# Transformer encoder block with adaptive modulation, two attention branches, gated feed-forward

A Trainium2 kernel in Tile, and a series of changes to it. Each change is traced through the code, then its result is given.

The kernel runs one encoder block over 512 tokens of width 2048: projections, two attention branches with sigmoid gates, an output projection, and a gated feed-forward part. For most matrix products each fp32 operand is split into a high and a low F32R half (`split`, on ScalarE and VectorE), and the products accumulate in eight PSUM banks under the tags `mm`, `S`, `T` and `Y`. The second modulation is computed in the background: generators in `mods` multiply `ada2_w` blocks into `acc` on VectorE, and `row_sum`, `row_products` and `keep` reduce `acc` over partitions and store the result to DRAM. These follow-up steps sit in `soon` with a delay; an entry with delay d runs in the (d + 1)th `pump()` after it is queued, and `behind` keeps the splits, matmuls and copies of these three functions in program order. Pools with few slots per tag, such as `io` with three, tie this background work to the main loops.

## The inputs

The reference program's inputs, by name, type and shape:

~~~text
x: float32 [1, 512, 2048]
c: float32 [1, 2048]
w_ada: float32 [1, 2048, 12288]
b_ada: float32 [1, 12288]
norm1_w: float32 [1, 2048]
w_in: float32 [1, 2048, 8704]
q_norm_w: float32 [1, 128]
k_norm_w: float32 [1, 128]
nat_rpb: float32 [1, 8, 15, 31]
w_oa: float32 [1, 1024, 2048]
w_ob: float32 [1, 1024, 2048]
w_out: float32 [1, 2048, 2048]
norm2_w: float32 [1, 2048]
w_ffn_gate: float32 [1, 2048, 5632]
w_ffn_up: float32 [1, 2048, 5632]
w_ffn_down: float32 [1, 5632, 2048]
final_w: float32 [2048]
~~~

## The kernel

This version passes the check below. Parts that the changes do not touch are left out, as marked.

~~~python
import collections
import contextlib
import functools
import itertools
from contextlib import ExitStack
import numpy as np
import concourse.bass as bass
import concourse.tile as tile
from concourse import mybir
from concourse._compat import with_exitstack
from concourse.masks import make_identity
F32 = mybir.dt.float32
F32R = mybir.dt.float32r
AF = mybir.ActivationFunctionType
ALU = mybir.AluOpType
AX = mybir.AxisListType
P = 128
WARM = 12, 14
D = 2048
T = 512
NT = T // P
KT = D // P
HD = 128
GRID_W = 64
ROWS = T // GRID_W
WIN = 16
HALF = WIN // 2
DFF = 5632
FT = DFF // P
EPS = 1e-6
SCALE = HD ** -0.5
NEG = -1.0e30
QA, KA, VA, QB, KB, VB, GA, GB = 0, 1024, 1280, 1536, 2560, 3584, 4608, 6656
# ... lines 34 to 39 left out
def stream_order(n):
    return np.arange(T).reshape(T // n, 2, n // 2).transpose(0, 2, 1).reshape(T)
MERGED = stream_order(T // 2)
LAST = MERGED[MERGED]
# ... lines 44 to 84 left out
def encoder_block(ctx: ExitStack, tc, xp, xT, c, ada1_w, ada2_w, b_ada, norm1_w, w_in, q_norm_w, k_norm_w, bias,
                  w_oa, w_ob, w_out, norm2_w, w_gate, w_up, w_down, final_w, rope, out):
    nc = tc.nc
    V, S, G = nc.vector, nc.scalar, nc.gpsimd
    const = ctx.enter_context(tc.tile_pool(name="const", bufs=1))
    small = ctx.enter_context(tc.tile_pool(name="small", bufs=4))
    ps = ctx.enter_context(tc.tile_pool(name="ps", bufs=1, space=bass.MemoryType.PSUM))
    edge = ctx.enter_context(tc.tile_pool(name="edge", bufs=1, side="right"))
    edge.tile([P, 56], F32, name="edge")
    wp = tc.alloc_tile_pool(name="wp", bufs=3, side="right")
    io = tc.alloc_tile_pool(name="io", bufs=3, side="right")
    aside = tc.alloc_tile_pool(name="aside", bufs=2, side="right")
# ... lines 97 to 99 left out
    def more_buffers(raw, whl):
        wbufs["more"] = {"raw": raw, "whl": whl}
        taken.update({t: -1 - taken[t] for t in ("raw", "whl")})
    def buffer(tag, shape, dt, first, name=None):
# ... lines 104 to 106 left out
        return (wp if n < first else wq).tile(shape, dt, tag=tag, name=name or tag, bufs=first if n < first else more)
    def raw_tile(name="raw"):
        return buffer("raw", [P, 1024], F32, wbufs["raw"], name)
# ... lines 110 to 113 left out
    dram = ctx.enter_context(tc.tile_pool(name="dram", bufs=1, space=bass.MemoryType.DRAM))
    def bank(tag):
        return ps.tile([P, 512], F32, tag=tag, name=tag, bufs={"mm": 4, "S": 2, "T": 1, "Y": 1}[tag])
    const.tile([P, 16], F32, name="left_edge")
    ident = const.tile([P, P], F32, name="ident")
    make_identity(nc, ident)
    ones = const.tile([P, P], F32, name="ones")
# ... lines 121 to 123 left out
    def split(hi, lo, src, eng=V, pin=lambda ins: ins):
        with tc.issue_after(hold[0].ins) if hold else contextlib.nullcontext():
            high = pin(S.activation(hi, src, AF.Copy))
        with tc.issue_after(hold[1].ins) if hold else contextlib.nullcontext():
            latest[:] = [high, pin(eng.tensor_sub(lo, src, hi))]
    def pair(pool, tag, width, bufs):
        return (pool.tile([P, width], F32R, tag=tag + "h", name=tag + "h", bufs=bufs),
                pool.tile([P, width], F32R, tag=tag + "l", name=tag + "l", bufs=bufs))
# ... lines 132 to 159 left out
    def slot():
        pace["due"] = min(pace["due"] + pace["rate"], 1.5)
        if pace["due"] >= 1 and (fetched or mod["next"] < mod["end"]):
            pace["due"] -= 1
            advance(mods)
    def pump():
        due = [f for n, f in soon if n <= 0]
        soon[:] = [(n - 1, f) for n, f in soon if n > 0]
        for f in due:
            f()
        if later:
            later.pop(0)()
        advance(bg)
        slot()
    def finish():
        while fetched or mod["next"] < mod["end"]:
            advance(mods)
        pace["rate"] = 0.0
        flush()
    def flush():
        while bg or soon:
            pump()
    def advance(work):
        if work:
            try:
                next(work[0])
            except StopIteration:
                work.pop(0)
                advance(work)
    def form1(ws, c0, g, xs, banks, evac):
        nk = 8 // g
        n = len(xs)
        for k0 in range(0, n, nk):
            m = min(nk, n - k0)
# ... lines 194 to 206 left out
    def form2(w, c0, xs, evac, r0=0, tiles=range(NT), tags=("mm",) * NT):
        n = len(xs)
        banks = {i: bank(tags[i]) for i in tiles}
        for k0 in range(0, n, 2):
            m = min(2, n - k0)
            hi, lo = wsplit(w, r0 + k0, m, c0, 512)
            for kk in range(m):
                xh, xl = xs[k0 + kk]
                for i in tiles:
                    sl = slice(i * P, (i + 1) * P)
                    mm3(banks[i], xh[:, sl], xl[:, sl], hi[:, kk], lo[:, kk], k0 + kk == 0, k0 + kk == n - 1, 256)
                if kk == m // 2 - 1:
                    slot()
            pump()
        for i in tiles:
            evac(i, banks[i])
    root = []
    def rsqrt_mean(ssq, n, width, ms=None, t=None):
        ms = (small.tile([P, 24], F32, tag="ms", name="ms") if ms is None else ms)[:, :width]
        r = small.tile([P, 24], F32, tag="rr", name="rr")[:, :width]
        t = (small.tile([P, 24], F32, tag="rt", name="rt") if t is None else t)[:, :width]
        V.tensor_scalar(ms, ssq, 1.0 / n, EPS, op0=ALU.mult, op1=ALU.add)
        return inverse_root(ms, r, t)
    def inverse_root(ms, r=None, t=None):
        r = small.tile([P, 24], F32, tag="rr", name="rr")[:, :1] if r is None else r
        t = small.tile([P, 24], F32, tag="rt", name="rt")[:, :1] if t is None else t
# ... lines 233 to 240 left out
    def square(src, acc):
        junk = io.tile([P, 512], F32, tag="io", name="junk")
        S.activation(junk, src, AF.Square, accum_out=acc)
    def row_rstd(acc):
        ssq = small.tile([P, 1], F32, tag="ssq", name="ssq")
        V.reduce_sum(ssq, acc, axis=AX.X)
        return rsqrt_mean(ssq, D, 1)
    p_x = tc.alloc_tile_pool(name="p_x", bufs=1, side="right")
    vrow = io.tile([P, 512], F32, tag="io", name="vrow")[:112, :P]
# ... lines 250 to 255 left out
    silu = p_x.tile([P, 1], F32, name="silu")
    S.activation(silu, ones[:, 0:1], AF.Silu)
    zero = lambda: p_x.tile([P, 1], F32, tag="zero", name="zero", bufs=1)
# ... lines 259 to 262 left out
    vec = const.tile([P, 112], F32, name="vec")
    cact = const.tile([P, KT], F32, name="cact")
# ... lines 265 to 271 left out
    s1 = const.tile([P, KT], F32, name="s1")
    t1 = const.tile([P, KT], F32, name="t1")
    s2 = const.tile([P, KT], F32, name="s2")
    t2 = const.tile([P, KT], F32, name="t2")
    mod = {"pool": None, "queue": nc.gpsimd, "next": 0, "end": 0, "accs": 2, "loads": 3}
    fetched = collections.deque()
    behind = tc.keep_in_program_order
    def fetch():
        while mod["pool"] and len(fetched) < mod["loads"] and mod["next"] < mod["end"]:
            n = mod["next"] + {2: 32, 3: 32, 4: -32, 5: -32}.get(mod["next"] // KT, 0)
            w = mod["pool"].tile([P, 1024], F32, tag="mw", name="mw", bufs=mod["loads"])
            mod["queue"].dma_start(w, ada2_w[n * P:(n + 1) * P, :])
            fetched.append(w)
            mod["next"] += 1
    def ada_done(y, k0, n, s, b_s, nw, t, b_t):
        sl = slice(k0, k0 + n)
# ... lines 288 to 290 left out
    def ada_acc(bias, done):
        acc = mod["pool"].tile([P, 1024], F32, tag="acc", name="acc", bufs=mod["accs"])
        if bias is not None:
            G.memset(acc, 0.0)
            nc.gpsimd.dma_start(acc[0:1, :], b_ada[:, bias:bias + 1024])
        for k in range(KT):
            fetch()
            part = fetched.popleft()
            if k == 0 and bias is None:
                behind(V.tensor_scalar(acc, part, cact[:, k:k + 1], None, op0=ALU.mult))
            else:
                behind(V.scalar_tensor_tensor(acc, part, cact[:, k:k + 1], acc, op0=ALU.mult, op1=ALU.add))
            fetch()
            if k == KT - 1:
                done(acc)
            yield
    ones_r = const.tile([P, P], F32R, name="ones_r")
    V.tensor_copy(ones_r, ones)
    def row_sum(acc, q, tag, dst, then=None):
        few = mod["loads"] == 1
        hl = [io.tile([P, 512], F32R, tag="io", name="acc" + t) if few else
              mod["pool"].tile([P, 512], F32R, tag="acc" + t, name="acc" + t, bufs=1) for t in "hl"]
        split(*hl, acc[:, q * 512:(q + 1) * 512], pin=behind)
        soon.append((1 if few else 2, lambda: row_products(hl, tag, dst, then)))
    def row_products(hl, tag, dst, then):
        y = bank(tag)
        for n, t in enumerate(hl):
            behind(nc.tensor.matmul(y, ones_r, t, start=n == 0, stop=n == 1))
        def keep():
            o = io.tile([P, 512], F32, tag="io", name="ada_o")
            behind(V.tensor_copy(o[0:1, :], y[0:1, :]))
            nc.gpsimd.dma_start(dst, o[0:1, :])
            if then:
                then()
        soon.append((1 if mod["loads"] == 1 else 2, keep))
    def ada_mod(k0, to):
        halves = [dram.tile([1, 512], F32, name=f"md{k0}{q}") for q in range(2)]
        def columns():
            y = io.tile([P, 512], F32, tag="io", name="ada_c")[:, :8]
            for q in range(2):
                nc.gpsimd.dma_start(y[:, 4 * q:4 * q + 4], halves[q].rearrange("o (k p) -> p (o k)", p=P))
            soon.append((2, lambda: ada_done(y, k0, 4, *to)))
        def done(acc):
            soon.append((1, functools.partial(row_sum, acc, 0, "Y", halves[0])))
            soon.append((4, functools.partial(row_sum, acc, 1, "Y", halves[1], lambda: soon.append((1, columns)))))
        return ada_acc(None, done)
    def ada_gate(col, dst, tags):
        return ada_acc(col, lambda acc: soon.extend((1 + q * (4 if mod["loads"] == 1 else 1),
                                                     functools.partial(row_sum, acc, q, tags[q], dst[q])) for q in range(2)))
    def rows(dst, src):
        for q in range(4):
            nc.gpsimd.dma_start(dst[:, q * 512:(q + 1) * 512], src[q].partition_broadcast(P).rearrange("p o d -> p (o d)"))
    p_h = tc.alloc_tile_pool(name="p_h", bufs=1, side="left")
    p_q = tc.alloc_tile_pool(name="p_q", bufs=1, side="left")
    st = lambda dt: p_q.tile([P, 512], dt, tag="st", name="st", bufs=2 * NT)
    q_acc = [st(F32) for _ in range(NT)]
    rp = p_q.tile([P, NT, 2, HD], F32, name="rp")
    g_acc = [p_x.tile([P, T], F32, name=f"g_acc{j}") for j in range(12)]
    xnT = [p_h.tile([P, T], F32, tag=f"h{k}l", name=f"xnT{k}") for k in range(KT)]
    sums = [p_x.tile([P, T], F32, name=f"sq_sum{e}") for e in range(2)]
    addends = list(sums)
    for k in range(KT):
        nc.sync.dma_start(xnT[k], xT[k * P:(k + 1) * P, :])
        if k < 2:
            S.activation(sums[k], xnT[k], AF.Square)
            continue
        sq = p_x.tile([P, T], F32, tag="sq", name="sq", bufs=5)
# ... lines 358 to 365 left out
    turn = itertools.cycle("SST")
    def wide(b, col, i):
        return nc.tensor.matmul(b[:, i * P:(i + 1) * P], col.to_broadcast([P, P]), ident, start=i == 0, stop=i == NT - 1,
                                skip_group_check=True)
    call = p_x.tile([P, D], F32, name="call")
# ... lines 371 to 389 left out
    def token_rstd():
        with tc.high_priority():
# ... lines 392 to 398 left out
            r = rsqrt_mean(ssq[:, :NT], D, NT, *(p_x.tile([P, 24], F32, tag=t, name=t, bufs=1) for t in ("first", "second")))
# ... lines 400 to 402 left out
            rw = p_x.tile([P, T], F32, name="rw")
            spread.append(S.activation(rw, rb, AF.Copy))
        return rw
    sg_a = [dram.tile([P, T], F32, name=f"sga{j}") for j in range(KT)]
    sg_b = [dram.tile([P, T], F32, name=f"sgb{j}") for j in range(KT)]
    kv_b = [bank("mm") for _ in range(NT)]
    hT = []
    sn = const.tile([P, KT], F32, name="sn")
    V.scalar_tensor_tensor(sn, b_sc1, 1.0, n1, op0=ALU.add, op1=ALU.mult)
    def ada1_part(k, j, y):
        raw = p_x.tile([P, D], F32, tag="raw", name="raw", bufs=3)
# ... lines 414 to 420 left out
    def ada1(k):
        y = small.tile([P, 2], F32, tag="ada_y", name="ada_y")
        ada1_part(k, 0, y[:, 0:1])
        with tc.issue_after(scaled(k).ins) if k < 4 else contextlib.nullcontext():
            ada1_part(k, 1, y[:, 1:2])
    hfs, scales = {}, {}
    def scaled(k):
        hfs[k] = io.tile([P, T], F32, tag="io", name="hf")
# ... lines 429 to 440 left out
    A_ENDS, B_ENDS = (0, 1, 2, 4, 8, 12, 16), (0, 2, 6, 10, 14, 16)
    GROUPS = ((QA, q_acc, A_ENDS), (GA, g_acc[:4], A_ENDS), (GA + 512, g_acc[4:8], B_ENDS), (GA + 1024, g_acc[8:], B_ENDS))
    halves = bank("Y")
    first_scale = []
    def ada1_halves(j):
        half = D // 2
        raw = p_x.tile([P, D], F32, tag="raw", name="raw", bufs=3)
        nc.sync.dma_start(raw, ada1_w[j * P:(j + 1) * P, :])
        y = small.tile([P, 2], F32, tag="ada_y", name="ada_y")
# ... lines 450 to 472 left out
    for k1 in range(1, KT + 1):
# ... lines 474 to 492 left out
        for c0, accs, ends in GROUPS:
# ... lines 494 to 497 left out
            for k in range(a0, k1, 2):
                m = min(2, k1 - k)
                hi, lo = wsplit(w_in, k, m, c0, 512)
                ws.update({k + e: (hi[:, e], lo[:, e]) for e in range(m)})
            for i, acc in enumerate(accs):
                sl = slice(i * P, (i + 1) * P)
                b = bank(next(turn))
                for k in range(a0, k1):
                    (wh, wl), (hh, hl) = ws[k], hT[k]
                    if accs is q_acc:
                        mm3(b, hh[:, sl], hl[:, sl], wh, wl, k == a0, k == k1 - 1, 256)
                    else:
                        mm3(b, wh[:, sl], wl[:, sl], hh, hl, k == a0, k == k1 - 1, 256)
                if a0 == 0:
                    S.activation(acc, b, AF.Copy)
                else:
                    V.tensor_add(acc, acc, b)
        if k1 < KT:
            ada1(k1)
    for j in range(12):
        nc.sync.dma_start(sg_a[j], g_acc[j])
    p_x.release()
    def keep_gate(dst):
        def evac(w, j, b):
            o = aside.tile([P, T], F32, tag="go", name="go")
            S.activation(o, b, AF.Sigmoid)
            nc.scalar.dma_start(dst[j], o)
        return evac
    def gates(dst, base, j0, j1):
        for j in range(j0, j1, 2):
            form1([w_in], base + j * P, 2, hT, [[bank("mm"), bank("mm")]], keep_gate(dst[j:]))
    def half(t, n=2):
        return t.rearrange("p (a q n) -> p a q n", q=2, n=256) if n == 2 else t.rearrange("p (q n) -> p q n", q=2)
    ORDER = (1, 2, 3, 5, 6, 7, 4)
    LATE = (1, 5, 6, 7, 4, 2, 3)
    HALVES = (1,), (2, 3), (5, 6), (7, 4)
    BANK = {1: "mm", 2: "mm", 3: "mm", 5: "mm", 6: "S", 7: "S", 4: "Y"}
    FIRST = {1: "S", 2: "S", 3: "Y", 5: "T", 6: "mm", 7: "mm", 4: "mm"}
# ... lines 536 to 542 left out
    def form_pool(name, side):
        return tc.alloc_tile_pool(name=name, bufs=1, side=side, reuse_waits="tile")
# ... lines 545 to 552 left out
    def wforms(w, k0, c0, turned=False, late=False):
        rt = []
        for a in range(2):
            raw, r3 = unit(w, k0 + 2 * a, 2, c0, 512)
            rt.append((raw, r3[:, :, :256], r3[:, :, 256:]))
        (_, b11, b12), (r1, b21, b22) = rt
        ta = wq.tile([P, 1024], F32, tag="ta", name="ta", bufs=2)
        tb = wq.tile([P, 1024], F32, tag="tb", name="tb", bufs=1)
        t1, t2_ = (half(ta)[:, a] for a in range(2))
        t3, t4 = (half(tb)[:, a] for a in range(2))
        V.tensor_sub(t1, b12, b11)
        V.tensor_sub(t2_, b22, t1)
        V.tensor_sub(t3, b22, b12)
        last_sum[:] = [V.tensor_sub(t4, *((b21, t2_) if turned else (t2_, b21))).ins]
        hl = [wtiles() for _ in range(4)]
        col = lambda e: lambda t: t.rearrange("p (q n) -> p q n", q=2)[:, :, e * 256:(e + 1) * 256]
        blk = lambda e: lambda t: half(t)[:, e]
        g0 = [t[:, :512].rearrange("p (q n) -> p q n", q=2) for t in hl[0]]
        parts = (b11, (lambda t: t,)), (r1, (col(0), col(1))), (ta, (blk(0), blk(1))), (tb, (blk(0), blk(1)))
        turn = (0, 2, 3, 1) if late else range(4)
        return split7([parts[n] for n in turn], [g0] + hl[1:], [HALVES[n] for n in turn])
    def xsums(s, sa=None, sb=None):
        sa = sa or wq.tile([P, 1024], F32, tag="ta", name="sa", bufs=2)
        sb = sb or wq.tile([P, 1024], F32, tag="tb", name="sb", bufs=1)
        (a11, a21), (a12, a22) = ([feature(s, a, t) for t in range(2)] for a in range(2))
        sa0, sa1, sb0, sb1 = (quarter(w, n) for w in (sa, sb) for n in range(2))
        V.tensor_add(sa0, a21, a22)
        V.tensor_sub(sa1, sa0, a11)
        V.tensor_sub(sb1, a12, sa1)
        V.tensor_sub(sb0, a11, a21)
        return sa, sb
    put_off = []
    def xforms(pool, s, sa, sb):
        blk = lambda w, n: w[:, n * 512:(n + 1) * 512].rearrange("p (q n) -> p q n", q=2)
        x56, x3 = pair(pool, "x56", 1024, 1), pair(pool, "x3", 512, 1)
# ... lines 588 to 601 left out
    def group7(wsrc, xs, order, dst, first_group=False, by_tokens=False):
# ... lines 603 to 630 left out
        with tc.high_priority():
            p1 = io.tile([P, 512], F32, tag="io", name="p1").rearrange("p (c n) -> p c n", c=2)
# ... lines 633 to 645 left out
    p_a = tc.alloc_tile_pool(name="p_a", bufs=1, side="right")
    behind(nc.sync.dma_start(rp, rope.rearrange("p (i s d) -> p i s d", i=NT, s=2)))
    nw = {}
    for nm, w in (("q", q_norm_w), ("k", k_norm_w)):
        nw[nm] = small.tile([P, HD], F32, tag=f"nw{nm}", name=f"nw{nm}", bufs=1)
        nc.sync.dma_start(nw[nm], w.partition_broadcast(P).rearrange("p o d -> p (o d)"))
    def head_ssq(src, nh, acc):
        for h in range(nh):
            junk = io.tile([P, 512], F32, tag="io", name="junk")[:, :HD]
            S.activation(junk, src[:, h * HD:(h + 1) * HD], AF.Square, accum_out=acc[:, h:h + 1])
    def norm_rope(src, nh, i, r, w, dst):
# ... lines 657 to 659 left out
        a, b, rot = (p_a.tile([P, 512], F32, tag="rt", name="rt", bufs=3) for _ in range(3))
# ... lines 661 to 673 left out
    def rstds(srcs, nh):
        ssq = small.tile([P, 16], F32, tag="ssq16", name="ssq16")[:, :NT * nh]
# ... lines 676 to 678 left out
        return [r[:, nh * i:nh * i + nh] for i in range(NT)]
    def normed(srcs, nh, w, dst):
        rs = rstds(srcs, nh)
        for i, r in enumerate(rs):
            norm_rope(srcs[i], nh, i, r, w, dst)
            yield
    def values():
        for i in range(NT):
            v = st(F32R)
            vA.append((v[:, :256], v[:, 256:]))
            split(*vA[i], kv[i][:, 256:])
            if i % 2:
                yield
    vA = []
    q = pair(p_a, "q", 4 * T, 1)
    bg.extend([normed(kv, 2, nw["k"], kT), normed(q_acc, 4, nw["q"], q), values()])
    q1 = [st(F32) for _ in range(NT)]
    form2(w_in, QA + 512, hT, lambda i, b: S.activation(q1[i], b, AF.Copy))
    flush()
    y_d = [dram.tile([P, T], F32, name=f"y{h}") for h in range(16)]
    def keep_y(h, yb):
        o = aside.tile([P, T], F32, tag="y", name="yo")
        S.activation(o.rearrange("p (h e i) -> p h e i", e=2, i=P), apart(yb), AF.Copy)
        nc.scalar.dma_start(y_d[h], o)
    def softmax(pool, src, scale, w, bufs=2):
        mx = small.tile([P, 1], F32, tag="mx", name="mx")
        V.reduce_max(mx, src, axis=AX.X)
        V.tensor_scalar(mx, mx, -scale, None, op0=ALU.mult)
        e = pool.tile([P, 512], F32, tag="e", name="e", bufs=bufs)[:, :w]
        sm = small.tile([P, 1], F32, tag="sm", name="sm")
        S.activation(e.rearrange("p (e i) -> p e i", e=2), src.rearrange("p (i e) -> p e i", e=2), AF.Exp, bias=mx, scale=scale,
                     accum_out=sm)
        rs = small.tile([P, 1], F32, tag="rs", name="rs")
# ... lines 712 to 714 left out
    def att_a(h, q, j, kv):
        kh, kl = (t[:, kv * T:(kv + 1) * T] for t in kT)
        vs = slice(kv * HD, (kv + 1) * HD)
        pts = []
        for i in range(NT):
            if i % 2 == 0:
                pts.append(pair(p_a, "pt", 2 * T, 3))
            sl = slice(j * T + i * P, j * T + (i + 1) * P)
            sc = bank("S")
            mm3(sc, q[0][:, sl], q[1][:, sl], kh, kl, True, True, T)
            e = softmax(p_a, sc, SCALE, T)
            tp = bank("T")
            for k in range(NT):
                nc.tensor.transpose(tp[:, k * P:(k + 1) * P], e[:, k * P:(k + 1) * P], ident)
            hi, lo = (t.rearrange("p (k q) -> p k q", k=NT)[:, :, i % 2 * P:(i % 2 + 1) * P] for t in pts[-1])
            split(hi, lo, tp.rearrange("p (k q) -> p k q", k=NT))
        yb = bank("Y")
        for n, pt in enumerate(pts):
            ys = yb[:, n * 256:(n + 1) * 256]
            for k in range(NT):
                ks = slice(k * 256, (k + 1) * 256)
                mm3(ys, vA[k][0][:, vs], vA[k][1][:, vs], pt[0][:, ks], pt[1][:, ks], k == 0, k == NT - 1, 256)
        keep_y(h, yb)
    for h in range(4):
        att_a(h, q, h, 0)
    q = pair(p_a, "q", 4 * T, 1)
    bg.append(normed(q1, 4, nw["q"], q))
    gates(sg_a, GA, 12, 16)
    flush()
    for h in range(4):
        att_a(4 + h, q, h, 1)
    p_a.release()
    p_q.release()
    p_o = []
    quarters = lambda t: t.rearrange("p (a t q n) -> p a t q n", a=2, t=2, q=2)
    class Cut:
        def __init__(self, tiles, t):
            self.tiles, self.t0 = tiles, t * 256
        def __getitem__(self, ix):
            c = ix[2] if len(ix) > 2 else slice(0, 256)
            return self.tiles[ix[1]][:, self.t0 + c.start:self.t0 + c.stop]
    hs, whole = [], []
    def whole_features(s):
        if s == 0:
            p_o.append(tc.alloc_tile_pool(name="p_o", bufs=1, side="right", reuse_waits="tile"))
        f = (p_o[0].tile([P, 2048], F32, tag="c", name="hc", bufs=1) if s != 1 else
             p_o[0].tile([P, 2048 + 64], F32, tag="whl", name="hw", bufs=1)[:, :2048])
# ... lines 762 to 764 left out
    def feature_forms(s):
        v = whole[s].rearrange("p (a q t n) -> p a q t n", a=2, q=2, t=2)
        a11, a21, a12, a22 = v[:, 0, :, 0], v[:, 0, :, 1], v[:, 1, :, 0], v[:, 1, :, 1]
        sa = p_o[0].tile([P, 1024], F32, tag="ta", name="sa", bufs=2)
        sb = p_o[0].tile([P, 1024], F32, tag="tb", name="sb", bufs=1)
# ... lines 770 to 783 left out
    FORMS = [None, None, wf(0), wf(1), ff(0), wf(2), ff(1), ff(2), wf(3), ff(3)]
# ... lines 785 to 788 left out
    v_d = [dram.tile([P, NT, 512], F32, name=f"vd{hh}") for hh in range(2)]
    def result():
        return wq.tile([P, 2048], F32, tag="c", name="c", bufs=1)
    def gates7(n):
        c = []
        def dst():
            c.append(result())
            v = quarters(c[0])
            return (v[:, 0, 0], v[:, 1, 0]), (v[:, 0, 1], v[:, 1, 1])
        group7(lambda s: wforms(w_in, 4 * s, GB + n * 512), hs, range(4), dst)
        S.activation(c[0], c[0], AF.Sigmoid)
        for f in range(4):
            nc.scalar.dma_start(sg_b[4 * n + f].rearrange("p (t n) -> p t n", t=2), quarters(c[0])[:, f // 2, :, f % 2])
# ... lines 802 to 806 left out
    for n in range(1, 4):
        gates7(n)
    for hh in range(2):
        values7(hh)
    wq.release()
    wq = None
    more_buffers(0, 0)
    p_w = tc.alloc_tile_pool(name="p_w", bufs=1, side="right")
    mod.update(pool=p_w, end=64)
    g1_d, g2_d = ([dram.tile([1, 512], F32, name=f"g{n}d{q}") for q in range(4)] for n in (1, 2))
    columns_of = lambda ks: (ada_mod(k, (s2, b_sc2, n2, t2, b_sh2)) for k in ks)
    gate_of = lambda c, dst, tags="YT": (ada_gate(c * D + q * 512, dst[q:], tags) for q in (0, 2))
    mods.extend(columns_of((0, 4)))
    mods.extend(gate_of(2, g1_d))
    mods.extend(columns_of((8, 12)))
    for half_gate in gate_of(5, g2_d, "TT"):
        mods.extend((half_gate, iter([None] * 4)))
    fetch()
    p_b = tc.alloc_tile_pool(name="p_b", bufs=1, side="right")
    def att_b(h, q, k, v, vs):
        bm = p_b.tile([P, 512], F32, tag="bm", name="bm", bufs=2)
        nc.scalar.dma_start(bm, bias[h * P:(h + 1) * P, :])
        edge = bm.rearrange("p (g n) -> p g n", g=2)
        inner = edge[:, 1:2].to_broadcast([P, 2, 256])
        by = lambda t: t.rearrange("p (k n) -> p k n", n=P)
        rows_of = lambda t, g: t[:, g * P:(g + 1) * P]
        keys_of = lambda t, g: by(t)[:, g - 1:g + 1] if g else by(t)[:, 0::3]
        pt = pair(p_b, "pt", 1024, 2)
        for gs, b2, o in (((1, 2), inner, 512), ((0, 3), edge, 0)):
            sc = bank("S")
            for n, g in enumerate(gs):
                mm3(sc[:, n * 256:(n + 1) * 256].rearrange("p (i e) -> p i e", e=2), *(rows_of(t, g) for t in q),
                    *(keys_of(t, g).rearrange("p e i -> p i e") for t in k), True, True)
            s = p_b.tile([P, 512], F32, tag="sb", name="sb", bufs=2)
            s2v = s.rearrange("p (g n) -> p g n", g=2)
            V.scalar_tensor_tensor(s2v, sc.rearrange("p (g n) -> p g n", g=2), SCALE, b2, op0=ALU.mult, op1=ALU.add)
            mx, sm, rs = (small.tile([P, 2], F32, tag=t, name=t) for t in ("mx2", "sm2", "rs2"))
            V.reduce_max(mx, s2v, axis=AX.X)
            V.tensor_scalar(mx, mx, -1.0, None, op0=ALU.mult)
            e = p_b.tile([P, 512], F32, tag="e", name="e", bufs=3)
            for n in range(2):
                S.activation(e[:, n * 256:(n + 1) * 256].rearrange("p (e i) -> p e i", e=2),
                             s[:, n * 256:(n + 1) * 256].rearrange("p (i e) -> p e i", e=2), AF.Exp, bias=mx[:, n:n + 1],
                             accum_out=sm[:, n:n + 1])
            V.reciprocal(rs, sm)
            for n in range(2):
                V.tensor_scalar(e[:, n * 256:(n + 1) * 256], e[:, n * 256:(n + 1) * 256], rs[:, n:n + 1], None, op0=ALU.mult)
            tp = bank("T")
            for j, at in enumerate((0, 1, 2, 3) if o else (2, 3, 1, 0)):
                nc.tensor.transpose(tp[:, j * P:(j + 1) * P], e[:, at * P:(at + 1) * P], ident)
            split(*(t[:, o:o + 512] for t in pt), tp)
            slot()
        yb = bank("Y")
        for n, (kk, at, to) in enumerate(((1, slice(5, 7), slice(2, 4)), (0, slice(3, 5), slice(1, 3)),
                                          (2, slice(0, 8, 7), slice(0, 4, 3)), (3, slice(1, 3), slice(0, 2)))):
            mm3(by(yb)[:, to], v[kk][0][:, vs], v[kk][1][:, vs], *(by(t)[:, at] for t in pt), n == 0, n == NT - 1,
                skip_group_check=True)
        o = aside.tile([P, T], F32, tag="y", name="yo")
        for to, src in ((o[:, :320], yb[:, 192:]), (o[:, 320:], yb[:, :192])):
            S.activation(to, src, AF.Copy)
        nc.scalar.dma_start(y_d[8 + h], o)
# ... lines 868 to 875 left out
    def attended2(j):
        yr = raw_tile("yr")
        for e in range(2):
            nc.sync.dma_start(yr[:, e * T:(e + 1) * T], y_d[2 * j + e])
        hl = [p_m[0].tile([P, 1024], F32R, tag=f"m{2 * j + e}h", name=f"ya{j}{t}", bufs=1) for e, t in enumerate("hl")]
        split(*hl, yr)
        ya.extend(tuple(t[:, e * T:(e + 1) * T] for t in hl) for e in range(2))
    p_m = []
    def attended(hl, h):
        yr = aside.tile([P, T], F32, tag="y", name="yr")
        nc.sync.dma_start(yr, y_d[h])
        split(*hl, yr)
    later.extend([lambda: None] * 4 + [lambda: pace.update(rate=0.6)])
    for hp in range(4):
        hh, h0 = hp // 2, 2 * hp
        qs, ks = [pair(p_b, "q", T + 64, 3) for _ in range(2)], [pair(p_b, "k", T, 3) for _ in range(2)]
        form1([w_in], QB + h0 * HD, 2, hT, [[bank("mm"), bank("mm")]], lambda w, j, b: queries(*qs[j], b))
        form1([w_in], KB + h0 * HD, 2, hT, [[bank("mm"), bank("mm")]], lambda w, j, b: tokens_split(*ks[j], b))
        if hp % 2 == 0:
            v = [pair(p_b, "v", 512, NT) for _ in range(NT)]
            for i in range(0, NT, 2):
                vr = raw_tile("vr")
                nc.sync.dma_start(vr.rearrange("p (i n) -> p i n", i=2), v_d[hh][:, i:i + 2])
                for e in range(2):
                    split(*v[i + e], vr[:, e * 512:(e + 1) * 512])
        if hp == 3:
            p_h.release()
            p_m.append(tc.alloc_tile_pool(name="p_m", bufs=1, side="left", reuse_waits="tile"))
# ... lines 904 to 907 left out
    p_b.release()
    p_m = p_m[0]
    p_y = tc.alloc_tile_pool(name="p_y", bufs=1, side="right", reuse_waits="tile")
    yT = [pair(p_y, f"y{k}", T, 1) for k in range(8)]
    oa = [p_m.tile([P, 1024], F32, tag=f"m{j}l", name=f"oa{j}", bufs=1) for j in range(8)]
    class Tokens:
# ... lines 914 to 918 left out
    def gated(src, dst):
        def evac(w, j, b):
            g = io.tile([P, T], F32, tag="io", name="g")
            nc.sync.dma_start(g, src[j])
            if any(src[j] is t for t in sg_a[:12]):
                S.activation(g, g, AF.Sigmoid)
            V.tensor_mul(dst(j), g, b)
        return evac
    turn = itertools.cycle(("mm", "mm", "S"))
    later.extend([lambda: None] * 3 + [lambda h=h: attended(yT[h], 8 + h) for h in range(8)])
    for j in range(0, KT, 2):
        tag = next(turn)
        form1([w_oa], j * P, 2, ya, [[bank(tag), bank(tag)]], gated(sg_a[j:], lambda e: oa[j // 2][:, e * 512:(e + 1) * 512]))
    finish()
    p_w2 = tc.alloc_tile_pool(name="p_w2", bufs=1, side="left", reuse_waits="tile")
    mod.update(pool=p_w2, end=96)
    pace["rate"] = 0.5
    mx, mT = [], []
    for j in range(0, KT, 2):
        o = [p_y.tile([P, T], F32, tag="o", name="o", bufs=4) for _ in range(2)]
        tag = next(turn)
        form1([w_ob], j * P, 2, yT, [[bank(tag), bank(tag)]], gated(sg_b[j:], lambda e: o[e]))
        for e in range(2):
            V.tensor_add(o[e], o[e], oa[j // 2][:, e * 512:(e + 1) * 512])
        mx.append(pair(p_m, f"m{j // 2}", 1024, 1))
        for e in range(2):
            mT.append(tuple(Tokens(half(t)[:, :, e]) for t in mx[-1]))
            (mh, ml), o3 = (t.t for t in mT[-1]), o[e].rearrange("p (t n) -> p t n", t=2)
            if j + 2 < KT:
                split(mh, ml, o3)
            else:
                V.tensor_copy(mh, o3)
                V.tensor_sub(ml, o3, mh)
    p_y.release()
    p_w.release()
    aside.release()
    more_buffers(1, 2)
    wq = tc.alloc_tile_pool(name="wq", bufs=1, side="right", reuse_waits="tile")
    x2_d = dram.tile([T, D], F32, name="x2d")
    mod["queue"] = nc.sync
    p_r = tc.alloc_tile_pool(name="p_r", bufs=1, side="right", reuse_waits="tile")
    gate = p_r.tile([P, D], F32, name="gate1")
    xc = {cc: p_r.tile([P, NT, 512], F32, tag=f"x{cc}", name=f"x{cc}") for cc in (3, 2)}
    xn = [None, None, xc[2], p_r.tile([P, NT, 512], F32, tag="n3", name="n3")]
    xc.update({cc: p_r.tile([P, NT, 512], F32, tag=f"x{cc}", name=f"x{cc}") for cc in (0, 1)})
    xn[:2] = xc[0], xc[1]
    sq2 = [small.tile([P, 4], F32, tag=f"sq{i}", name=f"sq{i}", bufs=1) for i in range(NT)]
    x3d = xp.rearrange("(i p) d -> p i d", p=P)
    def load_x(cc):
        nc.sync.dma_start(xc[cc], x3d[:, :, cc * 512:(cc + 1) * 512])
    for cc in range(4):
        later.extend([lambda: None] * (2 if cc < 2 else 3))
        if cc == 1:
            later.append(lambda: rows(gate, g1_d))
        later.append(functools.partial(load_x, cc))
    def residual(cc, g, ssq, eng, x, keep=None):
        cs = slice(cc * 512, (cc + 1) * 512)
        def evac(i, b):
            o = io.tile([P, 512], F32, tag="io", name="ro")
            V.tensor_mul(o, b, g[:, cs])
            eng.tensor_add(x(i, cc), x(i, cc), o)
            if ssq:
                square(x(i, cc), ssq[i][:, cc:cc + 1])
            if keep is not None:
                t0 = i // 2 * 256 + i % 2
                nc.sync.dma_start(keep[t0:t0 + 255:2, cs], x(i, cc))
        return evac
    def w_out_pass(cc, tiles):
        tags = ("mm", "mm", "S", "S") if cc == 0 else ("mm",) * NT
        form2(w_out, cc * 512, mT, lambda i, b: residual(cc, gate, sq2, V if cc == 3 and i % 2 else G,
                                                         lambda i, cc: xc[cc][:, i], x2_d)(i, b), tiles=tiles, tags=tags)
    def norm(tiles):
        for i in tiles:
            r = row_rstd(sq2[i])
            for cc in (2, 3, 0, 1) if i >= 2 else range(4):
                if (i + cc) % 2:
                    S.activation(xn[cc][:, i], xc[cc][:, i], AF.Copy, scale=r)
                else:
                    V.tensor_scalar(xn[cc][:, i], xc[cc][:, i], r, None, op0=ALU.mult)
# ... lines 998 to 1002 left out
    def h2_part(s, a, t):
        tp = bank(next(turn))
        for q in range(2):
            for c in range(2):
# ... lines 1007 to 1013 left out
    def first_half():
        for _ in range(4):
            yield
        for s in range(4):
            for a in range(2):
                h2_part(s, a, 0)
                yield
    pace["rate"] = 0.42
    for cc in range(2):
        w_out_pass(cc, range(NT))
    pace["rate"] = 0.3
    for cc in (2, 3):
        w_out_pass(cc, (0, 1))
    finish()
# ... lines 1028 to 1031 left out
    flush()
    norm((2, 3))
    p_w2.release()
    wbufs["at"] = 16
    SU = KT // 4
    FU = FT // 4
    f_x = {s: form_pool(f"f{s}", "left") for s in (2, 3)}
    hx = {}
    ff_d = [dram.tile([P, 2048], F32, name=f"ffd{n}") for n in range(FU)]
# ... lines 1041 to 1060 left out
    for s in (2, 3, 0, 1):
        for e in range(2):
            first_products(s, e, 1, False, (s, e) == (1, 1))
            if parts:
                h2_part(*parts.pop(0), 1)
                if not parts:
                    dummy = small.tile([P, 1], F32, tag="ssq", name="silu")
                    behind(S.activation(dummy, ones[:, 0:1], AF.Silu))
        if s not in f_x:
            sums = {0: xsums(0, raw_tile("sa"), raw_tile("sb")), 1: xsums(1)}
            p_r.release()
            ca = form_pool("ca", "right")
            f_x.update({n: form_pool(f"f{n}", "right") for n in (0, 1)})
            c_p = form_pool("c", "right")
        hx[s] = xforms(f_x[s], s, *(sums[s] if s < 2 else xsums(s)))
    cn = itertools.count()
    def c_tile(dt=F32, name="c"):
        n = next(cn) % 2
        c = (c_p if n else ca).tile([P, 2048], dt, tag=f"c{n}", name=name, bufs=1)
        return c, c.rearrange("p (a t q n) -> p a t q n", a=2, t=2, q=2)
    early = {}
    def ff_pair(unit_, a, hl, queue=nc.gpsimd, pin=lambda ins: ins):
        raw = raw_tile("ffr")
        queue.dma_start(raw, ff_d[unit_][:, a * 1024:(a + 1) * 1024])
        split(*hl, raw, pin=pin)
        return hl
    def first_pairs():
        early[0] = ff_pair(0, 0, [wq.tile([P, 1024], F32R, tag="ta", name=f"e0{t}", bufs=2) for t in "hl"], nc.sync)
        early[1] = ff_pair(0, 1, [c_p.tile([P, 1024], F32R, tag=t, name="e1", bufs=1) for t in ("mw", "acc")], nc.sync)
    mod.update(pool=c_p, queue=nc.gpsimd, end=128, accs=1, loads=1)
    for n in range(FU):
        cs = []
        for w in (w_gate, w_up):
            c, v = c_tile()
            cs.append(c)
            if n == 0 and w is w_gate:
                for f in range(4):
                    S.activation(v[:, f // 2, :, f % 2], banks[f].rearrange("p (t n) -> p t n", t=2), AF.Silu)
                continue
            dst = (v[:, 0, 0], v[:, 1, 0]), (v[:, 0, 1], v[:, 1, 1])
            def wsrc(s):
                d = wforms(w, 4 * s, n * 512)
                if n and s % 3 == 0:
                    advance(mods)
                if s == 1 and n == FU - 1 and w is w_up:
                    finish()
                    first_pairs()
                return d
            group7(wsrc, hx, (2, 3, 0, 1), dst, w is w_up and n == 0)
            if w is w_gate:
                S.activation(c, c, AF.Silu)
        for a in range(2):
            sl = slice(a * 1024, (a + 1) * 1024)
            V.tensor_mul(cs[1][:, sl], cs[1][:, sl], cs[0][:, sl])
        (nc.sync if n < FU - 1 else nc.gpsimd).dma_start(ff_d[n], cs[1])
    wbufs["at"] = 0
    for p in (c_p, f_x[1], f_x[0], ca, f_x[3], f_x[2], p_m):
        p.release()
    p_s = form_pool("p_s", "left")
    p_e = form_pool("p_e", "right")
    p_s.tile([P, 16], F32, name="s_edge")
    slots = [[p_s.tile([P, n], F32R, tag=f"s{j}{n}", name=f"s{j}") for n in (4096, 3072)] for j in range(2)]
    areas = [p_s.tile([P, 4096 + 64], F32R, tag=f"a{j}", name=f"a{j}") for j in (1, 0)][::-1]
    slots.append([p_e.tile([P, n + 64], F32R, tag=f"s2{n}", name="s2")[:, 16:16 + n] for n in (3072, 4096)][::-1])
    acc_d = [dram.tile([P, NT, 512], F32, name=f"accd{cc}") for cc in range(4)]
    def acc_tile():
        return p_e.tile([P, NT, 512], F32, tag="acc", name="acc", bufs=2)
# ... lines 1128 to 1141 left out
    def sforms(j, u):
# ... lines 1143 to 1146 left out
        sa = wq.tile([P, 1024], F32, tag="ta", name="sa", bufs=2)
        sb = wq.tile([P, 1024], F32, tag="tb", name="sb", bufs=1)
# ... lines 1149 to 1168 left out
    def down_group(cc, ss, cl, acc, behind, lead=(), stir=None, late=False, after_lead=False):
# ... lines 1170 to 1214 left out
        with tc.high_priority():
            p1, u1, v1 = (io.tile([P, 512], F32, tag="io", name=n).rearrange("p (c n) -> p c n", c=2) for n in "pqv")
# ... lines 1217 to 1250 left out
        def behind(u):
            if cc < 2 and u == 3:
                ahead[8][cc] = ff_pair(8, cc, place(1, cc, 0))
            if cc == 3 and u < 4:
                bg.append(sforms(u - 2, u + 4))
# ... lines 1256 to 1263 left out
    xr = p_e.tile([P, 3072 + 64], F32, tag="s23072", name="xr")
    xo = [xr[:, :2048].rearrange("p (i n) -> p i n", i=NT)]
    fl = p_e.tile([P, 4096 + 64], F32R, tag="s24096", name="fl")
    wl = {}
    x2p_d = [dram.tile([P, NT, 512], F32, name=f"x2pd{cc}") for cc in range(3)]
    sq3 = [small.tile([P, 4], F32, tag=f"sq{i}", name=f"sq3{i}", bufs=1) for i in range(NT)]
# ... lines 1270 to 1275 left out
    def late(cc):
        def behind(u):
            if cc == 0 and u == 8:
                while bg:
                    pump()
            if cc == 1 and u > 7:
                a = u - 8
                xl_pairs.append(ff_pair(10, a, [fl[:, a * 2048 + e * 1024:a * 2048 + (e + 1) * 1024] for e in range(2)],
                                        pin=tc.keep_in_program_order))
            if u == 7 and due:
                due.pop()()
            if cc == 3 and u == 6:
                xa = p_s.tile([P, 2, NT, 512], F32, tag="s04096", name="xa")
                xb = p_s.tile([P, NT, 512], F32, tag="s03072", name="xb")
                x2.extend((xa[:, 0], xa[:, 1], xb))
            if cc == 3 and u == 7:
                x2.append(p_s.tile([P, NT, 512], F32, tag="s13072", name="xd"))
                gf = p_s.tile([P, 2, D], F32, tag="s14096", name="gf")
                wide2.extend((gf[:, 0], gf[:, 1]))
                rows(wide2[0], g2_d)
            if cc == 3 and u == 9:
                for c in range(2):
                    us = [gated_split(k, c, *wtiles()) for k in range(0, 4, 2)]
                    wl[c] = [tuple(t[:, e * 512:(e + 1) * 512] for t in hl) for hl in us for e in range(2)]
                for c in range(3):
                    nc.gpsimd.dma_start(x2[c], x2p_d[c])
                nc.scalar.dma_start(wide2[1], final_w.partition_broadcast(P))
# ... lines 1303 to 1330 left out
    for cc in range(2, 4):
        wt = p_s.tile([P, 4096 + 64], F32R, tag=f"a{3 - cc}", name=f"w{cc}")
# ... lines 1333 to 1337 left out
    def column(i, cc, b, c0, n, acc):
# ... lines 1339 to 1341 left out
        if cc == 2:
            g = io.tile([P, 512], F32, tag="io", name="ro")[:, :n]
# ... lines 1344 to 1346 left out
        S.activation(io.tile([P, 512], F32, tag="io", name="junk")[:, :n], to, AF.Square, accum_out=acc)
    last_sq = small.tile([P, 2], F32, tag="ssq", name="last_sq")
    for i in range(NT):
# ... lines 1350 to 1361 left out
        if i < NT - 1:
            r = row_rstd(sq3[i])
            for cc in range(4):
                cs = slice(cc * 512, (cc + 1) * 512)
                V.scalar_tensor_tensor(x2[cc][:, i], x2[cc][:, i], r, fw[:, cs], op0=ALU.mult, op1=ALU.mult)
                (nc.scalar if cc % 2 else nc.sync).dma_start(out[i * P:(i + 1) * P, cs], x2[cc][:, i])
            continue
        with tc.high_priority():
            V.reduce_sum(last_sq[:, 1:2], sq3[i], axis=AX.X)
            V.tensor_scalar(last_sq[:, 1:2], last_sq[:, 1:2], 1.0 / D, EPS, op0=ALU.mult, op1=ALU.add)
            ms = small.tile([P, 24], F32, tag="ms", name="ms")[:, :1]
            V.scalar_tensor_tensor(ms, last_sq[:, 0:1], 1.0 / D, last_sq[:, 1:2], op0=ALU.mult, op1=ALU.add)
            r = inverse_root(ms)
        for cc in (1, 3, 0, 2):
            if cc == 1:
                S.activation(x2[cc][:, i], x2[cc][:, i], AF.Copy, scale=r)
            else:
                V.tensor_scalar(x2[cc][:, i], x2[cc][:, i], r, None, op0=ALU.mult)
            (nc.scalar if cc == 1 else nc.sync).dma_start(out[i * P:(i + 1) * P, cc * 512:(cc + 1) * 512], x2[cc][:, i])
    p_s.release()
    p_e.release()
    wq.release()
    io.release()
    wp.release()
def kernel(x, c, w_ada, b_ada, norm1_w, w_in, q_norm_w, k_norm_w, nat_rpb, w_oa, w_ob, w_out, norm2_w,
           w_ffn_gate, w_ffn_up, w_ffn_down, final_w):
# ... lines 1388 to 1401 left out
    aps = {n: nc.dram_tensor(f"in_{n}", a.shape, mybir.dt.from_np(a.dtype), kind="ExternalInput").ap()
           for n, a in arrays.items()}
    out = nc.dram_tensor("out_0", (T, D), F32, kind="ExternalOutput").ap()
# ... lines 1405 to 1409 left out
~~~

## The check

Each version is built for the chip and then run in the instruction-level simulator with its race detector on. The run must end, and the outputs must be finite and agree with the reference within bounds. A version can fail by a data race (a PSUM bank conflict among them), a semaphore race, a deadlock, NaN or inf, wrong values, a read of memory that it has not written, or a refusal by the build. The simulator fills memory that was never written with NaN and refuses most reads of bytes that still belong to an earlier tile. Tile gives a tile its slot at its first write; tiles of one tag take their slots in the order in which the code first writes them, while other ready work may be reordered; a deadlock over slots is found when the kernel is built.

## Change 1, to the kernel above

~~~diff
--- before.py
+++ after.py
@@ -175,6 +175,7 @@
         while fetched or mod["next"] < mod["end"]:
             advance(mods)
         pace["rate"] = 0.0
+        print("L234 before flush()", mod["next"], len(soon), len(mods), pace, len(fetched))
         flush()
     def flush():
         while bg or soon:
@@ -516,6 +517,7 @@
             ada1(k1)
     for j in range(12):
         nc.sync.dma_start(sg_a[j], g_acc[j])
+    print("L628 before p_x.release()", mod["next"], len(soon), len(mods), pace, len(fetched))
     p_x.release()
     def keep_gate(dst):
         def evac(w, j, b):
@@ -694,6 +696,7 @@
     bg.extend([normed(kv, 2, nw["k"], kT), normed(q_acc, 4, nw["q"], q), values()])
     q1 = [st(F32) for _ in range(NT)]
     form2(w_in, QA + 512, hT, lambda i, b: S.activation(q1[i], b, AF.Copy))
+    print("L838 before flush()", mod["next"], len(soon), len(mods), pace, len(fetched))
     flush()
     y_d = [dram.tile([P, T], F32, name=f"y{h}") for h in range(16)]
     def keep_y(h, yb):
@@ -740,10 +743,13 @@
     q = pair(p_a, "q", 4 * T, 1)
     bg.append(normed(q1, 4, nw["q"], q))
     gates(sg_a, GA, 12, 16)
+    print("L890 before flush()", mod["next"], len(soon), len(mods), pace, len(fetched))
     flush()
     for h in range(4):
         att_a(4 + h, q, h, 1)
+    print("L893 before p_a.release()", mod["next"], len(soon), len(mods), pace, len(fetched))
     p_a.release()
+    print("L894 before p_q.release()", mod["next"], len(soon), len(mods), pace, len(fetched))
     p_q.release()
     p_o = []
     quarters = lambda t: t.rearrange("p (a t q n) -> p a t q n", a=2, t=2, q=2)
@@ -885,7 +891,7 @@
         yr = aside.tile([P, T], F32, tag="y", name="yr")
         nc.sync.dma_start(yr, y_d[h])
         split(*hl, yr)
-    later.extend([lambda: None] * 4 + [lambda: pace.update(rate=0.6)])
+    later.extend([lambda: None] * 4 + [lambda: pace.update(rate=0.55)])
     for hp in range(4):
         hh, h0 = hp // 2, 2 * hp
         qs, ks = [pair(p_b, "q", T + 64, 3) for _ in range(2)], [pair(p_b, "k", T, 3) for _ in range(2)]
@@ -899,12 +905,14 @@
                 for e in range(2):
                     split(*v[i + e], vr[:, e * 512:(e + 1) * 512])
         if hp == 3:
+            print("L1074 before p_h.release()", mod["next"], len(soon), len(mods), pace, len(fetched))
             p_h.release()
             p_m.append(tc.alloc_tile_pool(name="p_m", bufs=1, side="left", reuse_waits="tile"))
             for j in range(4):
                 attended2(j)
         for j in range(2):
             att_b(h0 + j, qs[j], ks[j], v, slice((hp % 2 * 2 + j) * HD, (hp % 2 * 2 + j + 1) * HD))
+    print("L1081 before p_b.release()", mod["next"], len(soon), len(mods), pace, len(fetched))
     p_b.release()
     p_m = p_m[0]
     p_y = tc.alloc_tile_pool(name="p_y", bufs=1, side="right", reuse_waits="tile")
@@ -929,6 +937,7 @@
     for j in range(0, KT, 2):
         tag = next(turn)
         form1([w_oa], j * P, 2, ya, [[bank(tag), bank(tag)]], gated(sg_a[j:], lambda e: oa[j // 2][:, e * 512:(e + 1) * 512]))
+    print("L1110 before finish()", mod["next"], len(soon), len(mods), pace, len(fetched))
     finish()
     p_w2 = tc.alloc_tile_pool(name="p_w2", bufs=1, side="left", reuse_waits="tile")
     mod.update(pool=p_w2, end=96)
@@ -949,7 +958,9 @@
             else:
                 V.tensor_copy(mh, o3)
                 V.tensor_sub(ml, o3, mh)
+    print("L1130 before p_y.release()", mod["next"], len(soon), len(mods), pace, len(fetched))
     p_y.release()
+    print("L1131 before p_w.release()", mod["next"], len(soon), len(mods), pace, len(fetched))
     p_w.release()
     aside.release()
     more_buffers(1, 2)
@@ -1018,19 +1029,20 @@
             for a in range(2):
                 h2_part(s, a, 0)
                 yield
-    pace["rate"] = 0.42
     for cc in range(2):
         w_out_pass(cc, range(NT))
-    pace["rate"] = 0.3
     for cc in (2, 3):
         w_out_pass(cc, (0, 1))
+    print("L1216 before finish()", mod["next"], len(soon), len(mods), pace, len(fetched))
     finish()
     norm((0, 1))
     bg.append(first_half())
     for cc in (2, 3):
         w_out_pass(cc, (2, 3))
+    print("L1221 before flush()", mod["next"], len(soon), len(mods), pace, len(fetched))
     flush()
     norm((2, 3))
+    print("L1223 before p_w2.release()", mod["next"], len(soon), len(mods), pace, len(fetched))
     p_w2.release()
     wbufs["at"] = 16
     SU = KT // 4
@@ -1068,6 +1080,7 @@
                     behind(S.activation(dummy, ones[:, 0:1], AF.Silu))
         if s not in f_x:
             sums = {0: xsums(0, raw_tile("sa"), raw_tile("sb")), 1: xsums(1)}
+            print("L1267 before p_r.release()", mod["next"], len(soon), len(mods), pace, len(fetched))
             p_r.release()
             ca = form_pool("ca", "right")
             f_x.update({n: form_pool(f"f{n}", "right") for n in (0, 1)})
@@ -1075,7 +1088,7 @@
         hx[s] = xforms(f_x[s], s, *(sums[s] if s < 2 else xsums(s)))
     cn = itertools.count()
     def c_tile(dt=F32, name="c"):
-        n = next(cn) % 2
+        n = next(cn) % 3
         c = (c_p if n else ca).tile([P, 2048], dt, tag=f"c{n}", name=name, bufs=1)
         return c, c.rearrange("p (a t q n) -> p a t q n", a=2, t=2, q=2)
     early = {}
@@ -1086,8 +1099,8 @@
         return hl
     def first_pairs():
         early[0] = ff_pair(0, 0, [wq.tile([P, 1024], F32R, tag="ta", name=f"e0{t}", bufs=2) for t in "hl"], nc.sync)
-        early[1] = ff_pair(0, 1, [c_p.tile([P, 1024], F32R, tag=t, name="e1", bufs=1) for t in ("mw", "acc")], nc.sync)
-    mod.update(pool=c_p, queue=nc.gpsimd, end=128, accs=1, loads=1)
+        e1, _ = c_tile(F32R, "e1")
+        early[1] = ff_pair(0, 1, [e1[:, :1024], e1[:, 1024:]], nc.sync)
     for n in range(FU):
         cs = []
         for w in (w_gate, w_up):
@@ -1100,10 +1113,7 @@
             dst = (v[:, 0, 0], v[:, 1, 0]), (v[:, 0, 1], v[:, 1, 1])
             def wsrc(s):
                 d = wforms(w, 4 * s, n * 512)
-                if n and s % 3 == 0:
-                    advance(mods)
                 if s == 1 and n == FU - 1 and w is w_up:
-                    finish()
                     first_pairs()
                 return d
             group7(wsrc, hx, (2, 3, 0, 1), dst, w is w_up and n == 0)
~~~

The change adds prints, alters or drops `pace["rate"]` settings, removes the feed-forward phase's `mod.update`, `advance(mods)` and `finish()`, and rotates `c_tile` over three tags, one serving `e1`. Two things are to be checked: whether all of `g2_d` is written before `rows(wide2[0], g2_d)` reads it, and whether `c0`, `c1` and `c2` fit and each is reused only after its last reader.

`g2_d` is filled by the two halves of `gate_of(5, g2_d, "TT")`: each pops 16 blocks from `fetched`, and then `row_sum`, `row_products` and `keep` store its parts. `fetch` loads only while `mod["next"] < mod["end"]`. The four column groups and the first gate use 96 blocks, and `mod.update(pool=p_w2, end=96)` is the last limit set. Once `finish()` has brought `next` to 96, the test reads 96 < 96. `fetched` stays empty, `slot` does not advance, and the calls in `wsrc` are gone.

In `c_tile`, `c0` lies in `ca`, while `c1` and `c2` take 8 + 8 KiB per partition of `c_p`, where `c1`, `mw` and `acc` took 8 + 4 + 4. A tag returns after three calls, when the `V.tensor_mul` or the store that reads it has been issued. `e1` is call 22 and follows call 19 on `c1`. This place holds.

`rows(wide2[0], g2_d)` still broadcasts the four `g2_d` tiles over 128 partitions. Their memory was never written, so every element read is NaN.

Verdict: it produces NaN or inf.

Result: the version produced NaN or inf.

~~~text
NonfiniteError: g2d0_6271 has 65536 nan elements, 100%
~~~

## Change 2, to the kernel above

~~~diff
--- before.py
+++ after.py
@@ -322,7 +322,7 @@
             nc.gpsimd.dma_start(dst, o[0:1, :])
             if then:
                 then()
-        soon.append((1 if mod["loads"] == 1 else 2, keep))
+        soon.append((2, keep))
     def ada_mod(k0, to):
         halves = [dram.tile([1, 512], F32, name=f"md{k0}{q}") for q in range(2)]
         def columns():
@@ -335,8 +335,8 @@
             soon.append((4, functools.partial(row_sum, acc, 1, "Y", halves[1], lambda: soon.append((1, columns)))))
         return ada_acc(None, done)
     def ada_gate(col, dst, tags):
-        return ada_acc(col, lambda acc: soon.extend((1 + q * (4 if mod["loads"] == 1 else 1),
-                                                     functools.partial(row_sum, acc, q, tags[q], dst[q])) for q in range(2)))
+        return ada_acc(col, lambda acc: soon.extend((1 + q, functools.partial(row_sum, acc, q, tags[q], dst[q]))
+                                                    for q in range(2)))
     def rows(dst, src):
         for q in range(4):
             nc.gpsimd.dma_start(dst[:, q * 512:(q + 1) * 512], src[q].partition_broadcast(P).rearrange("p o d -> p (o d)"))
@@ -516,6 +516,7 @@
             ada1(k1)
     for j in range(12):
         nc.sync.dma_start(sg_a[j], g_acc[j])
+    print("L628 before p_x.release()", mod["next"], len(soon), len(mods), pace, len(fetched))
     p_x.release()
     def keep_gate(dst):
         def evac(w, j, b):
@@ -694,6 +695,7 @@
     bg.extend([normed(kv, 2, nw["k"], kT), normed(q_acc, 4, nw["q"], q), values()])
     q1 = [st(F32) for _ in range(NT)]
     form2(w_in, QA + 512, hT, lambda i, b: S.activation(q1[i], b, AF.Copy))
+    print("L838 before flush()", mod["next"], len(soon), len(mods), pace, len(fetched))
     flush()
     y_d = [dram.tile([P, T], F32, name=f"y{h}") for h in range(16)]
     def keep_y(h, yb):
~~~

The change removes the `mod["loads"] == 1` cases from the delays of `keep` and `ada_gate`, so these two use one set of delays in every phase, and adds prints. Two things are to be checked: whether the three `io` slots can serve both halves' `acch` and `accl` alongside their other users, and whether the second `row_products` can claim bank `T` given where the first half's `keep` is issued.

In the last phase `mod["loads"]` is 1, so `few` puts each half's `acch` and `accl` in `io`, which has three slots. Counting pumps from `done`, the first `row_sum` runs in pump 2 and the second, now at delay 2, in pump 3. The first `row_products`, queued at delay 1, runs in pump 4. The first pair holds two slots and the second `acch` the third. The second `accl` needs a slot that only the first `row_products` frees, by reading its pair.

Those matmuls are pinned by `behind` after the TensorE work issued before them. The products of `group7` need banks emptied through `p1`, also an `io` tile, and first writes of one tag follow code order. So `accl` waits for the pinned matmuls, these for earlier products, the products for banks, the banks for `p1`, and `p1` for `accl`.

Bank `T` would be requested again in pump 5, two pumps before the first `keep` reads it, but `io` stops first. `acc` keeps an unfinished reader, so the next `G.memset` waits too.

Verdict: it deadlocks.

Result: the version deadlocked.

~~~text
DeadlockException: Deadlock detected!
Tile acc_16287 (needed by I-16288, InstMemset from kernel.py::294) is waiting for a slot of tag 'acc' (without tag= or offset=, a tile's tag is its name) of pool 'c' (bufs=1); all of that tag's slots are held by acc_11652.
Tile mw_16291 (needed by I-16292, InstDMACopy from kernel.py::283) is waiting for a slot of tag 'mw' (without tag= or offset=, a tile's tag is its name) of pool 'c' (bufs=1); all of that tag's slots are held by mw_15273.
Tile accl_15576 (needed by I-15578, InstTensorTensor from kernel.py::128) is waiting for a slot of tag 'io' of pool 'io' (bufs=3); all of that tag's slots are held by acch_15465, acch_15575, accl_15466.
[cut]
~~~

## Change 3, to the kernel above

~~~diff
--- before.py
+++ after.py
@@ -1068,6 +1068,7 @@
                     behind(S.activation(dummy, ones[:, 0:1], AF.Silu))
         if s not in f_x:
             sums = {0: xsums(0, raw_tile("sa"), raw_tile("sb")), 1: xsums(1)}
+            print("L1254 before p_r.release()", mod["next"], len(soon), len(mods), pace, len(fetched))
             p_r.release()
             ca = form_pool("ca", "right")
             f_x.update({n: form_pool(f"f{n}", "right") for n in (0, 1)})
@@ -1087,6 +1088,7 @@
     def first_pairs():
         early[0] = ff_pair(0, 0, [wq.tile([P, 1024], F32R, tag="ta", name=f"e0{t}", bufs=2) for t in "hl"], nc.sync)
         early[1] = ff_pair(0, 1, [c_p.tile([P, 1024], F32R, tag=t, name="e1", bufs=1) for t in ("mw", "acc")], nc.sync)
+    steps = itertools.count()
     mod.update(pool=c_p, queue=nc.gpsimd, end=128, accs=1, loads=1)
     for n in range(FU):
         cs = []
@@ -1100,9 +1102,10 @@
             dst = (v[:, 0, 0], v[:, 1, 0]), (v[:, 0, 1], v[:, 1, 1])
             def wsrc(s):
                 d = wforms(w, 4 * s, n * 512)
-                if n and s % 3 == 0:
-                    advance(mods)
+                if n and s % 3:
+                    advance(mods) if next(steps) % 5 < 4 else None
                 if s == 1 and n == FU - 1 and w is w_up:
+                    print("L1296 before finish()", mod["next"], len(soon), len(mods), pace, len(fetched))
                     finish()
                     first_pairs()
                 return d
@@ -1378,7 +1381,9 @@
             else:
                 V.tensor_scalar(x2[cc][:, i], x2[cc][:, i], r, None, op0=ALU.mult)
             (nc.scalar if cc == 1 else nc.sync).dma_start(out[i * P:(i + 1) * P, cc * 512:(cc + 1) * 512], x2[cc][:, i])
+    print("L1601 before p_s.release()", mod["next"], len(soon), len(mods), pace, len(fetched))
     p_s.release()
+    print("L1602 before p_e.release()", mod["next"], len(soon), len(mods), pace, len(fetched))
     p_e.release()
     wq.release()
     io.release()
~~~

The change moves `advance(mods)` in `wsrc` from `s` 0 and 3 to `s` 1 and 2, skips every fifth such call, and adds prints. Two things are to be checked: whether the steps and `row_sum` chain left to the last `finish()` can obtain `io` slots and bank `T` inside `group7`, and whether the first half gate's `row_sum` reads of `acc` permit the second's `G.memset`.

From `n` = 1 there are 20 `group7` calls, hence 40 calls at `s` 2 and 1, of which `next(steps) % 5 < 4` runs 32. With rate 0.0 and `due` capped at 1.5, `slot` adds at most one. Sixteen steps, four idle steps and sixteen more are queued, so `finish()` gets three or four steps of a half already open. In its `flush()`, `row_sum` runs in pump 2, `row_products` in 4, the second `row_sum` and then the first `keep` in 6, the second `row_products` in 8. The first pair's matmuls are thus issued before the second pair takes the third `io` slot and a freed one. `T` is not in `BANK`, and `keep` reads it before pump 8. The first half's chain has the same pump order.

The first half's `done` is step 16 and the next `G.memset` step 21. Counted from zero these are calls 18 and 25, or 17 and 23 with a step from `slot`: at least three whole `group7` calls. The version it starts from passes with five advances, at most 2¾ calls, under the same delays. Both `row_sum` reads therefore precede the memset.

Verdict: it passes the check.

Result: the version passed the check.

## Change 4, to the kernel above

~~~diff
--- before.py
+++ after.py
@@ -175,6 +175,7 @@
         while fetched or mod["next"] < mod["end"]:
             advance(mods)
         pace["rate"] = 0.0
+        print("L234 before flush()", mod["next"], len(soon), len(mods), pace, len(fetched))
         flush()
     def flush():
         while bg or soon:
@@ -278,7 +279,7 @@
     behind = tc.keep_in_program_order
     def fetch():
         while mod["pool"] and len(fetched) < mod["loads"] and mod["next"] < mod["end"]:
-            n = mod["next"] + {2: 32, 3: 32, 4: -32, 5: -32}.get(mod["next"] // KT, 0)
+            n = mod["next"]
             w = mod["pool"].tile([P, 1024], F32, tag="mw", name="mw", bufs=mod["loads"])
             mod["queue"].dma_start(w, ada2_w[n * P:(n + 1) * P, :])
             fetched.append(w)
@@ -311,7 +312,7 @@
         hl = [io.tile([P, 512], F32R, tag="io", name="acc" + t) if few else
               mod["pool"].tile([P, 512], F32R, tag="acc" + t, name="acc" + t, bufs=1) for t in "hl"]
         split(*hl, acc[:, q * 512:(q + 1) * 512], pin=behind)
-        soon.append((1 if few else 2, lambda: row_products(hl, tag, dst, then)))
+        soon.append((2, lambda: row_products(hl, tag, dst, then)))
     def row_products(hl, tag, dst, then):
         y = bank(tag)
         for n, t in enumerate(hl):
~~~

The change makes `fetch` load `ada2_w` blocks in plain index order, delays `row_products` by 2 in every phase, and adds a print. Two things are to be checked: whether each block `fetch` delivers belongs to the `ada_acc` that consumes it in the order of `mods`, and whether the three `io` slots suffice while `acch` and `accl` wait longer when `mod["loads"]` is 1.

`mods` holds columns 0 and 4, the two halves of `gate_of(2, g1_d)`, columns 8 and 12, then the last gate. Each `ada_acc` pops 16 blocks, so positions 32 to 63 go to the first gate and 64 to 95 to columns 8 and 12. In the passing kernel the dictionary in `fetch` turns positions 32 to 63 into blocks 64 to 95, and 64 to 95 into 32 to 63. With `n = mod["next"]` the first gate receives blocks 32 to 63, which are the weights of columns 8 and 12, and those columns receive the gate's. All blocks are `[P, 1024]`, so nothing is refused.

When `mod["loads"]` is 1, the first `row_sum` runs in pump 2, its `row_products` in 5, the second `row_sum` in 6, `keep` in 7 and the second `row_products` in 9. The first pair's reader is issued before the second pair is written, so the three `io` slots suffice.

The crossed weights decide. `g1_d` scales every `w_out` result in `residual`, and `s2` and `t2` are wrong for columns 8 to 15, so the output is finite but wrong.

Verdict: it gives wrong values.

Result: the version gave wrong values.

~~~text
output 0 (1, 512, 2048): relative error 1.334e+00 (under 2e-2 is asked for); farthest at (0, 200, 731): 8.602688789367676 for -4.991936683654785
~~~
